# A change to a kernel

A Trainium2 kernel in Tile. Each change is traced through the code before it is run; then its result is given, and at the end why.

## The inputs

From the reference program:

~~~python
D_MODEL = 1024
BATCH = 1
SEQ = 256
DEPTH = 1
CHUNK = 64
GLA_HEADS = 4
GLA_DK = 64
GLA_DV = 128
GLA_GATE_RANK = 16
GLA_TAU = 16.0
ATT_HEADS = 8
ATT_DH = 64
IDX_HEADS = 8
IDX_DH = 32
TOPK_MAX = 256
Q_BLOCK = CHUNK
REL_BUCKETS = 32
REL_MAX_DIST = 128
N_GROUPS = 4
EXPERTS_PER_GROUP = 8
N_EXPERTS = N_GROUPS * EXPERTS_PER_GROUP
EXPERT_TOPK = 2
D_EXPERT = 128
EPS = 1e-6
GLA_QK_W = GLA_HEADS * GLA_DK
GLA_V_W = GLA_HEADS * GLA_DV
ATT_W = ATT_HEADS * ATT_DH
IDX_Q_W = IDX_HEADS * IDX_DH
SPLITS = (GLA_QK_W, GLA_QK_W, GLA_V_W, GLA_V_W, GLA_GATE_RANK, ATT_W, ATT_W, ATT_W, IDX_Q_W, IDX_DH, IDX_HEADS, D_MODEL, D_MODEL)
D_IN = 2 * GLA_QK_W + 2 * GLA_V_W + GLA_GATE_RANK + 3 * ATT_W + IDX_Q_W + IDX_DH + IDX_HEADS + 2 * D_MODEL
HEAD_DIM = 64
N_HEADS_FOX = 8
N_HEADS_DIL = 8
D_FOX = N_HEADS_FOX * HEAD_DIM
D_DIL = N_HEADS_DIL * HEAD_DIM
D_MIX = D_FOX + D_DIL
D_PROJ = 3 * D_FOX + 3 * D_DIL + N_HEADS_FOX
BLOCK = 128
ROPE_THETA = 10000.0
NEG = -1e30
def setup_inputs(seed=0):
    out = dict(first_inputs(seed))
    for name, value in second_inputs(seed + 1).items():
        if name != "x":
            out[name + "_2"] = value
    return out
def setup_inputs(seed=0):
    import zlib
    import numpy as np
    out = dict(_drawn_inputs(seed))
    spreads = {}
    factors = {'g_gla': 3.052,
     'g_q': 8.0,
     'g_k': 4.145,
     'b_re': 8.0,
     'q_norm_fox_2': 4.034,
     'q_norm_dil_2': 3.678,
     'k_norm_dil_2': 3.412,
     'out_norm_fox_2': 10.774,
     'out_norm_dil_2': 11.099,
     'b_router_group_2': 15.439,
     'b_router_expert_2': 27.009,
     'norm_ffn_2': 5.396}
    for name, (base, spread) in spreads.items():
        noise = np.random.default_rng([zlib.crc32(name.encode()), seed]).standard_normal(out[name].shape)
        drawn = base * np.exp(spread * noise) if base else spread * noise
        out[name] = jnp.asarray(drawn.astype(out[name].dtype))
    for name, factor in factors.items():
        out[name] = (out[name] * factor).astype(out[name].dtype)
    return out
~~~

## The kernel

This version passes the check below. Parts that the changes do not touch are left out, as marked.

~~~python
import math
from collections import deque
from contextlib import ExitStack
import ml_dtypes
import numpy as np
import concourse.bass as bass
import concourse.tile as tile
from concourse import mybir
from concourse._compat import with_exitstack
F32 = mybir.dt.float32
F32R = mybir.dt.float32r
BF16 = mybir.dt.bfloat16
# ... lines 13 to 17 left out
P = 128
T = 256
NT = 2
D = 1024
EPS = 1e-6
NEG = -1e30
CAP = 32
# ... lines 25 to 28 left out
WCOLS = 4096
# ... lines 30 to 36 left out
        self.at, self.parts, self.n = {}, [], 0
# ... lines 38 to 42 left out
        self.at[name] = (self.n, a.shape[1])
# ... lines 44 to 49 left out
def t5_bucket(rel):
    half, exact = 16, 8
# ... lines 52 to 61 left out
    def feat(name, shape=(8, P)):
# ... lines 63 to 82 left out
    same = (i[:, None] // 64) == (i[None, :] // 64)
# ... lines 84 to 122 left out
def two_blocks(ctx: ExitStack, tc: tile.TileContext, A: dict, at: dict, out: bass.AP):
    nc = tc.nc
    const = ctx.enter_context(tc.tile_pool(name="const", bufs=1))
    more = ExitStack()
    stream_a = ctx.enter_context(tc.tile_pool(name="stream_a", bufs=1))
    psum = ctx.enter_context(tc.tile_pool(name="psum", bufs=1, space=PSUM))
    slots = deque([(stream_a, N_STREAM)] * N_STREAM)
# ... lines 130 to 132 left out
        for _ in range(n):
            slots.insert(where, (pool, n))
    def keep_stream(where):
        pool = ctx.enter_context(tc.tile_pool(name="stream_k", bufs=1))
# ... lines 137 to 152 left out
    def open_phase(name, level="outer"):
        close_phase(level)
        pools[level] = stacks[level].enter_context(tc.tile_pool(name=name, bufs=1, side="right"))
    def bank(name="ps", bufs=4):
        return psum.tile([P, 512], F32, name=name, tag=name, bufs=bufs)
    def acc():
        return bank("acc", 4)
    def wtile(shape, dt=F32, *, tag, bufs, level=None):
        pool = const if level == "const" else pools[level or "outer"]
        return pool.tile(shape, dt, name=tag, tag=tag, bufs=bufs)
    def t4(shape, dt=F32):
        return wtile(shape, dt, tag="b4", bufs=b4[0], level="mid")
    def t5(shape, dt=F32):
        return wtile(shape, dt, tag="b5", bufs=2, level="misc")
    X = const.tile([P, NT, D], F32, name="X")
    packs = {}
    def load_pack(name, level="const"):
# ... lines 170 to 174 left out
    for tt in range(NT):
# ... lines 176 to 187 left out
    ident = con("ident")
# ... lines 189 to 195 left out
        ps = acc()
        for _ in range(n):
# ... lines 198 to 203 left out
    def wload(src, off, nk, n, step=8):
# ... lines 205 to 212 left out
    def split(v):
        n = 1
        for c in v.shape[1:]:
            n *= c
        r = []
        for tag in ("whi", "wlo"):
            t = wtile([P, 512], F32R, tag=tag, bufs=4)[:, :n]
            r.append(t if len(v.shape) == 2 else t.rearrange("p (k n) -> p k n", n=v.shape[2]))
# ... lines 221 to 223 left out
        with tc.high_priority(offset=SPLIT_AHEAD):
            turn[1] = nc.scalar.activation(r[0], v, AF.Copy)
# ... lines 226 to 235 left out
    def tok(tt):
        return slice(tt * P, (tt + 1) * P)
    def gemm_tok(ws, hT, accs, then=None):
        for k in range(8):
# ... lines 240 to 242 left out
            for w, ac in zip(ws, accs):
                wh, wl = split(w[:, k, :])
                products([(ac[tt][:, :w.shape[2]], [h[:, k, tok(tt)] for h in hT], (wh, wl), False, k == 0, k == 7, {})
                          for tt in range(NT)])
    def gemm_feat(w, hT, accs):
        for k in range(8):
            wh, wl = split(w[:, k, :])
            sl = [slice(b * P, (b + 1) * P) for b in range(4)]
            products([(accs[b // 2][:, (b % 2) * T:(b % 2 + 1) * T], (wh[:, sl[b]], wl[:, sl[b]]),
                       [h[:, k, :] for h in hT], True, k == 0 and b % 2 == 0, k == 7, {"skip_group_check": True})
                      for b in range(4)])
    def project(src, c0, ns, hT, then=None, step=8):
        ws = [wload(src, 8 * (c0 + sum(ns[:i])), 8, n, step) for i, n in enumerate(ns)]
        ac = [[acc() for _ in range(NT)] for _ in ns]
        gemm_tok(ws, hT, ac, then)
# ... lines 258 to 264 stand in the diff
        nc.vector.tensor_mul(t, y, y)
        nc.vector.tensor_mul(t, t, v)
        nc.vector.tensor_scalar(t, t, -0.5, 1.5, op0=OP.mult, op1=OP.add)
        nc.vector.tensor_mul(y, y, t)
        return y
    def token_rstd(r):
        ss = wtile([P, 2, NT], tag="ss", bufs=2)
        for c in range(2):
            for tt in range(NT):
                junk = wtile([P, 512], tag="sq", bufs=2, level="const")
                nc.scalar.activation(junk, X[:, tt, c * 512:(c + 1) * 512], AF.Square, accum_out=ss[:, c, tt:tt + 1])
        nc.vector.tensor_add(ss[:, 0], ss[:, 0], ss[:, 1])
        r.append(rsqrt_mean(ss[:, 0], NT, 1.0 / D))
    def to_feat(g):
        hi = wtile([P, 8, T], F32R, tag="aT_hi", bufs=1, level="inner")
        lo = wtile([P, 8, T], F32R, tag="aT_lo", bufs=1, level="inner")
        for kp in range(0, 8, 2):
            ps = bank()
            for tt in range(NT):
                for kk in range(2):
                    nc.tensor.transpose(ps[:, kk * T + tt * P:kk * T + (tt + 1) * P],
                                        X[:, tt, (kp + kk) * P:(kp + kk + 1) * P], ident)
            for kk in range(2):
                k = kp + kk
                s = ps[:, kk * T:(kk + 1) * T]
                nc.scalar.activation(hi[:, k, :], s, AF.Copy, scale=g[:, k:k + 1])
# ... lines 291 to 293 left out
    def scaled(dst, src, s):
        nc.scalar.activation(dst, src, AF.Copy, scale=s)
    def head_norm(ps2, rstd):
        q = t4([P, NT, 512])
        ss = wtile([P, NT, 8], tag="hss", bufs=2)
        for tt in range(NT):
            sq = wtile([P, 512], tag="sq", bufs=2, level="const")
            nc.scalar.activation(sq, ps2[tt], AF.Square, scale=rstd[:, tt:tt + 1])
            nc.vector.reduce_sum(ss[:, tt, :], sq.rearrange("p (h d) -> p h d", h=8), axis=AX.X)
        rs = rsqrt_mean(ss.rearrange("p t h -> p (t h)"), 16, 1.0 / 64)
        for tt in range(NT):
# ... lines 305 to 325 left out
        ps = bank()
# ... lines 327 to 342 left out
    def scores(tt, qT, kT, add_psum, add_sbuf, expo):
# ... lines 344 to 347 left out
        for prs in groups:
# ... lines 349 to 360 left out
            for r in range(2):
                if add_sbuf is not None:
                    add_sbuf(prob[:, r], pv[r], prs, r, tt, Kn)
                    nc.vector.reduce_max(mx[:, :, r], prob[:, r], axis=AX.X)
                else:
                    nc.vector.reduce_max(mx[:, :, r], pv[r], axis=AX.X)
            bias = expo(mx.rearrange("p n r -> p (n r)"), tt, 2 * prs[0], 2 * n)
            for s, pair in enumerate(prs):
                for r in range(2):
# ... lines 370 to 373 left out
                    done.append((h, prob, r, s))
        return tt, done, sm
    def values(scored, v):
        tt, done, sm = scored
# ... lines 378 to 380 left out
        o = bank()
        for b in range(0, len(todo), 4):
            ps = bank()
            for q, ((h, prob, r, s), kt) in enumerate(todo[b:b + 4]):
                nc.tensor.transpose(ps[:, q * P:(q + 1) * P], prob[:, r, s, tok(kt)], ident)
            pT = wtile([P, 512], tag="pT", bufs=2, level="const")
            if b % 8:
                nc.scalar.activation(pT, ps, AF.Copy)
            else:
                nc.vector.tensor_copy(pT, ps)
            for q, ((h, prob, r, s), kt) in enumerate(todo[b:b + 4]):
                nc.tensor.matmul(o[:, h * 64:(h + 1) * 64], pT[:, q * P:(q + 1) * P],
                                 v[:, kt, h * 64:(h + 1) * 64], start=kt == 0, stop=kt == tt)
        on = wtile([P, 512], tag="on", bufs=2, level="const")
        nc.vector.tensor_mul(on.rearrange("p (h d) -> p h d", h=8), o.rearrange("p (h d) -> p h d", h=8),
                             rc[:, :, None].to_broadcast([P, 8, 64]))
        return on
# ... lines 398 to 401 left out
    class Route:
        def __init__(self, g, wr, fast):
            self.fast = fast
            self.w = wtile([P, 8, 36], tag="wrg", bufs=1)
            nc.sync.dma_start(self.w.rearrange("p k n -> p (k n)"), A[wr])
            self.g = con(g)
            self.ss = wtile([P, 2, NT], tag="rss", bufs=1, level="const")
# ... lines 409 to 416 stand in the diff
                tc.keep_in_program_order(
                    nc.gpsimd.tensor_mul(self.w, self.w, self.g[:, :, None].to_broadcast([P, 8, 36])))
            xs = X[:, tt, c * 512:(c + 1) * 512]
            ps = bank()
            for k in range(4):
                nc.tensor.transpose(ps[:, k * P:(k + 1) * P], xs[:, k * P:(k + 1) * P], ident)
            h = wtile([P, 512], tag="pT", bufs=2, level="const")
            nc.vector.tensor_copy(h, ps)
            junk = wtile([P, 512], tag="sq", bufs=2, level="const")
            nc.scalar.activation(junk, xs, AF.Square, accum_out=self.ss[:, c, tt:tt + 1])
            for k in range(4):
# ... lines 428 to 437 stand in the diff
    r_ = []
    w = wload(w_in, 8 * IDX, 8, IDX_W, 2)
    load_pack("m1", "misc")
    ek = t4([P, A["ek"].shape[1]])
    packs["ek"] = ek
    nc.sync.dma_start(ek, A["ek"])
    load_pack("ck")
    before_b = const.tile([P, P], BF16, name="before_b")
    causal_b = const.tile([P, P], BF16, name="causal_b")
    relT = wtile([P, 512], tag="sq", bufs=2, level="const")
    dram = ctx.enter_context(tc.tile_pool(name="scratch", bufs=1, space=bass.MemoryType.DRAM))
    rel_d = dram.tile([8, 512], F32, name="rel_d")
    relB = wtile([P, 8, T], tag="relB", bufs=1, level="misc")
    a2 = [acc(), acc()]
# ... lines 452 to 454 left out
    ki = wtile([P, NT, 4, 32], tag="ki", bufs=1, level="misc")
    wi = wtile([P, NT, 8], tag="wi", bufs=1, level="misc")
    for tt in range(NT):
# ... lines 458 to 462 left out
    for tt in range(NT):
        ps = bank()
        for j in range(2):
            nc.tensor.transpose(ps[:, j * P:(j + 1) * P], qi[:, tt, j * P:(j + 1) * P], ident)
        nc.tensor.transpose(ps[:, 2 * P:3 * P], ki[:, tt].rearrange("p a d -> p (a d)"), ident)
        nc.scalar.activation(idxT[:, :, tok(tt)], ps[:, :3 * P].rearrange("p (j t) -> p j t", j=3), AF.Copy)
    masks = []
    for tt in range(NT):
        Kn = P * (tt + 1)
        sc = wtile([P, T], tag="score", bufs=2, level="misc")
        bk = [bank() for _ in range(4)]
        for j in range(2):
            for r in range(4):
                nc.tensor.matmul(bk[r][:, j * T:j * T + Kn], idxT[32 * r:32 * r + 32, j, tok(tt)],
# ... lines 477 to 488 left out
        for _ in range(8):
# ... lines 490 to 492 left out
        mk = wtile([P, T], BF16, tag="selmask", bufs=2, level="misc")
# ... lines 494 to 496 left out
    ps = bank()
# ... lines 498 to 509 left out
        ps = bank()
# ... lines 511 to 513 left out
    nc.gpsimd.tensor_copy(before_b, con("before"))
# ... lines 515 to 522 left out
    for tt in range(NT):
        scaled(vb[:, tt, :], a2[tt], rstd[:, tt:tt + 1])
    attT = [t4([P, 4, T], F32R) for _ in range(2)]
    for tt in range(NT):
        on = values(scores(tt, qTd, kTd, add_sel, add_rel, neg_max), vb)
# ... lines 528 to 532 left out
    for tt in range(NT):
# ... lines 534 to 537 left out
    ps = bank()
    for tt in range(NT):
# ... lines 540 to 543 left out
    for tt in range(NT):
        nc.tensor.matmul(zp[:, tt * T:(tt + 1) * T], alrT[:17, tok(tt)], con("wa2")[:17, :], start=True, stop=True)
    la = wtile([P, NT, 256], tag="la", bufs=1, level="misc")
    e = wtile([P, 512], tag="sq", bufs=2, level="const")
# ... lines 548 to 555 left out
    for tt in range(NT):
        nc.tensor.matmul(dp[:, tt * T:(tt + 1) * T], con("after"), la[:, tt, :], start=True, stop=True)
    ed = wtile([P, 512], tag="sq", bufs=2, level="const")
# ... lines 559 to 562 left out
    for tt in range(NT):
# ... lines 564 to 568 left out
        for tt in range(NT):
# ... lines 570 to 574 left out
    ps = bank()
    for pair in range(2):
        for tt in range(NT):
# ... lines 578 to 582 left out
    for tt in range(NT):
        scaled(vg[:, tt, :], a2[tt], rstd[:, tt:tt + 1])
    U = [bank() for _ in range(2)]
    for tt in range(NT):
# ... lines 587 to 604 left out
    for tt in range(NT):
# ... lines 606 to 613 left out
    for r in range(2):
        sq = wtile([P, 512], tag="sq", bufs=2, level="const")
# ... lines 616 to 622 left out
    for tt in range(NT):
        og = wtile([P, 512], tag="on", bufs=2, level="const")
# ... lines 625 to 635 left out
    for tt in range(NT):
        nc.gpsimd.tensor_mul(diag[:, tok(tt)], ident, rstd[:, tt:tt + 1].to_broadcast([P, P]))
    ps = bank()
# ... lines 639 to 661 left out
    route = Route("g_ffn", "wr1", True)
    wo.append(wload(A["w_out"], WCOLS, 8, 512))
    def xh(tt, c):
        return X[:, tt, c * 512:(c + 1) * 512]
    def mixed(b):
        ps = bank()
        s = slice(b * P, (b + 1) * P)
        for i, (w, src) in enumerate(((wg, glaT), (wa, attT))):
# ... lines 670 to 672 left out
        mm = wtile([P, 2, T], tag="on", bufs=2, level="const")
# ... lines 674 to 677 left out
        nc.scalar.activation(mh[:, b], m, AF.Copy)
        nc.vector.tensor_sub(ml[:, b], m, mh[:, b].bitcast(F32))
    def out_step(c, b, xo):
        wh, wl = split(wo[c][:, b, :])
        products([(xo[tt], (mh[:, b, tok(tt)], ml[:, b, tok(tt)]), (wh, wl), False, b == 0, b == 7, {})
                  for tt in range(NT)])
    xo = [[acc() for _ in range(NT)] for _ in range(2)]
# ... lines 685 to 687 left out
    route.room()
# ... lines 689 to 691 left out
    for b in range(8):
        out_step(1, b, xo[1])
        if b == 1:
            for tt in range(NT):
                nc.vector.tensor_add(xh(tt, 0), xh(tt, 0), xo[0][tt])
        if b == 3:
            route.part(0, 0)
        if b == 5:
            route.part(1, 0)
    for tt in range(NT):
        nc.vector.tensor_add(xh(tt, 1), xh(tt, 1), xo[1][tt])
        route.part(tt, 1)
    def moe(route, gI, br, wgate, wup, wdown, wlast, F, final, total):
        lp, ss, gI = route.lp, route.ss, con(gI)
        nc.vector.tensor_add(ss[:, 0], ss[:, 0], ss[:, 1])
        rstd = rsqrt_mean(ss[:, 0], NT, 1.0 / D)
# ... lines 708 to 716 stand in the diff
        R = range(NT)
        L, v4, eq, em, mk = (small(n, NT, c) for n, c in (("L", 36), ("v4", 4), ("eq", 4), ("em", 32), ("mk", 32)))
        gm, m4 = (small(n, NT, 1) for n in ("gm", "m4"))
        m8, mr = (small(n, NT, 8) for n in ("m8", "mr"))
        nc.gpsimd.memset(mr, 3e38)
        for tt in R:
            nc.vector.scalar_tensor_tensor(L[:, tt], lp[:, tt * 36:(tt + 1) * 36], rstd[:, tt:tt + 1], con(br),
                                           op0=OP.mult, op1=OP.add)
        nc.vector.reduce_max(gm, L[:, :, :4], axis=AX.X)
        nc.vector.tensor_tensor(eq, L[:, :, :4], gm.to_broadcast([P, NT, 4]), op=OP.is_equal)
        nc.vector.tensor_mul(eq, eq, con("rev4")[:, None, :].to_broadcast([P, NT, 4]))
        nc.vector.reduce_max(m4, eq, axis=AX.X)
        nc.vector.tensor_tensor(v4, eq, m4.to_broadcast([P, NT, 4]), op=OP.is_lt)
        nc.vector.scalar_tensor_tensor(em.rearrange("p t (g e) -> p t g e", g=4),
                                       v4[:, :, :, None].to_broadcast([P, NT, 4, 8]), NEG,
                                       L[:, :, 4:].rearrange("p t (g e) -> p t g e", g=4), op0=OP.mult, op1=OP.add)
        for tt in R:
            nc.vector.max(out=m8[:, tt], in_=em[:, tt])
        nc.vector.tensor_copy(mr[:, :, :2], m8[:, :, :2])
        for tt in R:
            nc.vector.match_replace(out=mk[:, tt], in_to_replace=mr[:, tt], in_values=em[:, tt], imm_value=-3e38)
        nc.vector.tensor_scalar(Ab, mk, -2e38, None, op0=OP.is_lt)
        pp = bank()
# ... lines 740 to 742 left out
        nc.tensor.matmul(pp[:, 32:64], ones_b, Ab[:, 0, :], start=False, stop=True)
        nc.tensor.matmul(pp[:, 64:96], ones_b, Ab[:, 0, :], start=True, stop=False)
        nc.tensor.matmul(pp[:, 64:96], ones_b, Ab[:, 1, :], start=False, stop=True)
        nc.vector.scalar_tensor_tensor(pos, Ab, -4096.0, pp[:, :64].rearrange("p (t e) -> p t e", t=2),
                                       op0=OP.mult, op1=OP.add)
# ... lines 748 to 754 stand in the diff
            return S
        keep_warm(4)
        S0 = select(0)
        n1 = F * 8 // 1024
        n2 = F // 128
        per = 2 * n1 + n2
        pieces = LAST_COLUMNS if n2 == 1 else tuple((r, 1) for r in range(n2))
        def wload_columns(c):
            w, r = stream_tile(), []
            for h, n in pieces:
                v = w[:, h * 1024:(h + n) * 1024]
                nc.sync.dma_start(v, bass.AP(tensor=wlast.tensor, offset=wlast.offset + c * P * WCOLS + h * 1024,
                                             ap=[[WCOLS, P], [1, n * 1024]]))
                r.append(v.rearrange("p (e n) -> p e n", e=4))
            return r
        def chunk(what, g, c):
            if what == 2 and g == 7:
                return wload_columns(c)
            src = (wgate, wup, wdown)[what]
            w = stream_tile()
# ... lines 775 to 780 stand in the diff
            if g < 8:
                order.append((0, g, 0))
            if g:
                order += [(2, g - 1, c) for c in range(n2)]
# ... lines 785 to 787 left out
        def fetch(n):
            while len(ready) < min(n, len(order)):
                if not final and len(ready) == len(order) - N_STREAM - 1:
                    shut_stream()
                ready.append(chunk(*order[len(ready)]))
        def take(*what):
            i = order.index(what)
# ... lines 795 to 801 stand in the diff
            nc.scalar.activation(j4[:, tt], L[:, tt, :4], AF.Exp, bias=ng[:, tt], accum_out=gs[:, tt])
            nc.scalar.activation(j8[:, tt, :2], m8[:, tt, :2], AF.Exp, bias=nm[:, tt], accum_out=den[:, tt])
            nc.scalar.activation(ex[:, tt], em[:, tt], AF.Exp, bias=nm[:, tt])
        tc.keep_in_program_order(nc.scalar.preload_act_table(AF.Silu))
        nc.vector.tensor_mul(f, gs, den)
        nc.vector.reciprocal(f, f)
        for tt in R:
            nc.vector.scalar_tensor_tensor(cw[:, tt, :, 1:], Ab[:, tt].rearrange("p (g e) -> p g e", e=4), f[:, tt],
                                           ex[:, tt].rearrange("p (g e) -> p g e", e=4), op0=OP.mult, op1=OP.mult)
            nc.vector.tensor_copy(cw[:, tt, :, 0], rstd[:, tt:tt + 1].to_broadcast([P, 8]))
        most = small("most_f", 1)
        nc.vector.reduce_max(most, pp[:, 64:96], axis=AX.X)
        most_i = wtile([P, 1], I32, tag="most", bufs=1)
        nc.vector.tensor_copy(most_i, most)
        def overflow():
# ... lines 817 to 850 stand in the diff
                        if n2 > 1:
                            v = v[:, :, :, bass.ds(s, 1)]
# ... lines 853 to 896 stand in the diff
                for i, (h, tt) in enumerate(todo):
                    nc.tensor.matmul(ps[:, kk * n:(kk + 1) * n], h[:, tt, kp + kk, :],
                                     S[:, tt].rearrange("p e s -> p (e s)"), start=i == 0, stop=i == len(todo) - 1)
            k = kp % (8 // gn)
            nc.vector.tensor_mul(XT[kp * gn // 8][:, k:k + 2, :], ps[:, :2 * n].rearrange("p (k s) -> p k s", k=2),
# ... lines 902 to 914 stand in the diff
            nc.vector.tensor_mul(sc[:, 4:8], ps[:, T + 1:T + 5], con("owner"))
            nc.vector.reduce_sum(sc[:, 1:2], sc[:, 4:8], axis=AX.X)
            nc.vector.tensor_mul(sc[:, 1:2], sc[:, 1:2], sc[:, 0:1])
            return ST, sc
        def combine(g, ST, yp, col, n):
            yh, yl = (wtile([P, 512], F32R, tag=tag, bufs=2, level="const")[:, :n] for tag in ("sq", "on"))
# ... lines 921 to 931 stand in the diff
            hid = wtile([P, n2, P], tag="on", bufs=2, level="const")
            nc.vector.scalar_tensor_tensor(hid.rearrange("s c p -> s p c"),
                                           gu[1][:, :F].rearrange("s (p c) -> s p c", c=n2), sc[:, 1:2],
# ... lines 935 to 941 stand in the diff
            nc.scalar.activation(t[:, :n2].rearrange("p c s -> p (c s)"), ps[:, :F], AF.Copy)
            return t
        def down(g, hT_, ST):
# ... lines 945 to 951 stand in the diff
                    for hf in range(2):
                        for j in range(4):
# ... lines 954 to 975 stand in the diff
                overflow()
# ... lines 977 to 989 stand in the diff
                        k = c * kn + kk
                        if i == 0 and fresh and k % 2 == 0 and k < 6:
                            gather(XT, S, k + 2)
                        for j in range(4):
                            mm = nc.tensor.matmul(gu[i][32 * j:32 * j + 32, :F],
                                             XT[k * gn // 8][:, k % (8 // gn), (g % gn) * P + 32 * j:(g % gn) * P + 32 * j + 32],
                                             w[:, j, kk * F:(kk + 1) * F], start=k == 0, stop=k == 7)
                        if i == 0 and c == 0 and kk == kn // 2 - 1 and last:
                            hT_ = turned(last[0])
                    if i == 0 and c == 0 and last:
                        down(g - 1, hT_, last[1])
# ... lines 1001 to 1006 stand in the diff
        down(7, turned(last[0]), last[1])
        if not final:
            more.close()
    moe(route, "g_ffn_i", "br1", A["w_gate"], A["w_up"], A["w_down"], A["w_last"], 128, False, 9)
# ... lines 1011 to 1017 left out
    w_in2 = A["w_in_2"]
# ... lines 1019 to 1022 left out
    def rope_tables(g):
        C = wtile([P, NT, 64], tag="ropeC", bufs=2, level="inner")
        S = wtile([P, NT, 64], tag="ropeS", bufs=2, level="inner")
        cos, sin = (con(n).rearrange("p (t d) -> p t d", t=2) for n in ("cos", "sin"))
        for hf in range(2):
# ... lines 1028 to 1030 left out
            nc.gpsimd.tensor_mul(S[:, :, hf * 32:hf * 32 + 32], sin, go)
        nc.gpsimd.tensor_scalar_mul(S[:, :, :32], S[:, :, :32], -1.0)
        return C, S
    def rope(q, g):
        C, S = rope_tables(g)
        r = t4([P, NT, 512])
        for tt in range(NT):
# ... lines 1038 to 1040 left out
            for hf in range(2):
                nc.vector.tensor_mul(u[:, :, hf * 32:hf * 32 + 32], qv[:, :, 32 - hf * 32:64 - hf * 32],
                                     S[:, tt, None, hf * 32:hf * 32 + 32].to_broadcast([P, 8, 32]))
# ... lines 1044 to 1059 left out
    for tt in range(NT):
# ... lines 1061 to 1067 left out
        junk = wtile([P, 512], tag="sq", bufs=2, level="const")
        feat_split(on, dst, tt, g)
        nc.scalar.activation(junk, on, AF.Square, accum_out=ss[:, tt:tt + 1])
    for tt in range(NT):
        on = values(scores(tt, qTr, kTr, None, add_dil, neg_max), vd)
# ... lines 1073 to 1099 left out
    nc.sync.dma_start(sel_b.rearrange("p h k -> p (h k)"), A["selrow"])
    def add_fox(o, hs, tt, Kn):
        for s, h in enumerate(hs):
            nc.tensor.matmul(o[:, s, :], sel_b[:96, h, :], cb[:96, :Kn], start=s == 0, stop=False,
                             skip_group_check=True)
        nc.tensor.matmul(o[:, :, Kn - P:Kn], ident_b, causal_b[:, None, :].to_broadcast([P, len(hs), P]),
                         start=False, stop=False, skip_group_check=True)
# ... lines 1107 to 1117 left out
    for tt in range(NT):
        scaled(va[:, tt, :], a2[tt], rstd[:, tt:tt + 1])
    wo2 = [wload(A["w_out_2"], (1 - i) * WCOLS, 4, D) for i in range(2)]
    close_phase("inner")
    route = Route("n_ffn", "wr2", False)
    open_stream(2, 3)
    foxT = [wtile([P, 4, T], F32R, tag="foxT", bufs=2) for _ in range(2)]
    fss = wtile([P, NT], tag="dss", bufs=2)
    def out_part(w, src, tts):
        xo = {(tt, c): acc() for tt in tts for c in range(2)}
        for c in range(2):
            for k in range(4):
                wh, wl = split(w[:, k, c * 512:(c + 1) * 512])
                products([(xo[tt, c], [x[:, k, tok(tt)] for x in src], (wh, wl), False, k == 0, k == 3, {})
                          for tt in tts])
        return xo
    def add_out(xo, rs):
        for (tt, c), a in xo.items():
            nc.vector.scalar_tensor_tensor(xh(tt, c), a, rs[:, tt:tt + 1], xh(tt, c), op0=OP.mult, op1=OP.add)
    on = values(scored[1], va)
    out_branch(on, foxT, fss, 1, con("gof"))
    add_out(out_part(wo2[0], dilT, (0, 1)), rsd)
# ... lines 1140 to 1146 stand in the diff
        xo = out_part(wo2[1], foxT, (tt,))
# ... lines 1148 to 1154 stand in the diff
    at = {n: (k, *v) for k, p in packs.items() for n, v in p.at.items()}
    arrays = {"x": a["x"], **{k: p.array() for k, p in packs.items()}}
    i = np.arange(P)
    sel = ((i[:, None] % 32) == np.arange(8)[None, :]) & (i[:, None] < 96)
    arrays["selrow"] = np.repeat(sel, P, 1).astype(ml_dtypes.bfloat16)
    arrays["wr1"] = router(a["w_rg"], a["w_re"].reshape(D, 32))
    arrays["wr2"] = router(a["w_router_group_2"], a["w_router_expert_2"].reshape(4, D, 8).transpose(1, 0, 2).reshape(D, 32))
    for n, k in (("w_in", 8), ("w_br_gla", 4), ("w_br_att", 4), ("w_out", 8), ("w_in_2", 8)):
        arrays[n] = by_column(a[n][0], k, LOADS[n])
# ... lines 1164 to 1171 stand in the diff
    w = a["w_down_2"][0, 28:].reshape(4, P, 4, 4, 256)
    arrays["w_last_2"] = np.ascontiguousarray(w.transpose(3, 1, 2, 0, 4)).reshape(4, P, WCOLS)
    return arrays, at
def kernel(**inputs):
    import concourse.bacc as _bacc
# ... lines 1177 to 1179 left out
    arrays, at = prepare(inputs)
    nc = _bacc.Bacc("TRN2", target_bir_lowering=False, num_devices=1)
    A = {n: nc.dram_tensor(n, v.shape, _mybir.dt.from_np(v.dtype), kind="ExternalInput").ap()
         for n, v in arrays.items()}
    out = nc.dram_tensor("out", (1, T, D), F32, kind="ExternalOutput").ap()
    with _tile.TileContext(nc) as tc:
        two_blocks(tc, A, at, out)
    r = _run(nc, [arrays], core_ids=[0])
    return r.results[0]["out"]
~~~

## The check

Each version is built for the chip and then run in the instruction-level simulator with its race detector on. The run must end, and the outputs must be finite and agree with the reference within bounds. A version can fail by a data race, a semaphore race, a deadlock, NaN or inf, wrong values, a read of memory that it has not written, or a refusal by the build. The simulator fills memory that was never written with NaN and refuses most reads of bytes that still belong to an earlier tile. Tile gives a tile its slot at its first write; tiles of one tag take their slots in the order in which the code first writes them, while other ready work may be reordered; a deadlock over slots is found when the kernel is built.

## Change 1, to the kernel above

~~~diff
--- before.py
+++ after.py
@@ -258,7 +258,7 @@
         return ac if len(ns) > 1 else ac[0]
     def rsqrt_mean(ss, n, scale):
         v, y, t = (wtile([P, 16], tag=tag, bufs=b, level="const")[:, :n]
-                   for tag, b in (("rs_v", 4), ("rs_y", 10), ("rs_t", 4)))
+                   for tag, b in (("rs_v", 2), ("rs_y", 10), ("rs_t", 2)))
         nc.vector.tensor_scalar(v, ss, scale, EPS, op0=OP.mult, op1=OP.add)
         nc.scalar.activation(y, v, AF.Ln)
         nc.scalar.activation(y, y, AF.Exp, scale=-0.5)
@@ -409,8 +409,7 @@
             self.lp, self.first = None, True
         def room(self):
             pool = more.enter_context(tc.tile_pool(name="routed", bufs=1))
-            names = ("H_hi", "H_lo") if self.fast else ("H",)
-            self.H = [pool.tile([P, NT, 8, P], F32R if self.fast else F32, name=n, tag=n, bufs=1) for n in names]
+            self.H = [pool.tile([P, NT, 8, P], F32R, name=n, tag=n, bufs=1) for n in ("H_hi", "H_lo")]
         def part(self, tt, c):
             if self.lp is None:
                 self.lp = bank()
@@ -428,10 +427,10 @@
                 nc.tensor.matmul(self.lp[:, tt * 36:(tt + 1) * 36], h[:, k * P:(k + 1) * P], self.w[:, 4 * c + k, :],
                                  start=self.first, stop=c == 1 and k == 3, skip_group_check=True)
                 self.first = False
-            xv = xs.rearrange("p (q k) -> p k q", k=8)
-            hs = [t[:, tt, :, c * 64:(c + 1) * 64] for t in self.H]
-            nc.scalar.activation(hs[0], xv, AF.Copy)
             if self.fast:
+                xv = xs.rearrange("p (q k) -> p k q", k=8)
+                hs = [t[:, tt, :, c * 64:(c + 1) * 64] for t in self.H]
+                nc.scalar.activation(hs[0], xv, AF.Copy)
                 nc.gpsimd.tensor_sub(hs[1], xv, hs[0].bitcast(F32))
     w_in = A["w_in"]
     hT = to_feat(con("g_mix"))
@@ -708,9 +707,10 @@
         open_phase("moe")
         if len(slots) < total:
             open_stream(total - len(slots), len(slots))
-        H = route.H
-        def small(name, *shape):
-            return wtile([P, *shape], tag=name, bufs=1)
+        H = route.H if route.fast else [X.rearrange("p t (k c) -> p t k c", k=8)]
+        one = 2 if route.fast else 1
+        def small(name, *shape, of=None):
+            return wtile([P, *shape], tag=of or name, bufs=1)
         cw = wtile([P, NT, 8, 5], tag="cw", bufs=1)
         pos = wtile([P, NT, 32], tag="pos", bufs=1)
         Ab = wtile([P, NT, 32], BF16, tag="Ab", bufs=1)
@@ -748,7 +748,7 @@
         gn = 2 if route.fast else 1
         def select(q):
             n = 4 * gn
-            S = wtile([P, NT, n, CAP], F32R if route.fast else F32, tag="S", bufs=2)
+            S = wtile([P, NT, n, CAP], F32R if route.fast else F32, tag="S", bufs=one)
             for tt in R:
                 nc.vector.tensor_tensor(S[:, tt], pos[:, tt, n * q:n * q + n, None].to_broadcast([P, n, CAP]),
                                         con("iota")[:, None, :].to_broadcast([P, n, CAP]), op=OP.is_equal)
@@ -775,6 +775,8 @@
             nc.sync.dma_start(w, bass.AP(tensor=src.tensor,
                                          offset=src.offset + (g * src.shape[1] + c) * P * WCOLS,
                                          ap=[[WCOLS, P], [1, WCOLS]]))
+            if what == 2 and n2 > 1:
+                return [w[:, c_ * 1024:(c_ + 1) * 1024].rearrange("p (e n) -> p e n", e=4) for c_ in range(n2)]
             return w.rearrange("p (e n) -> p e n", e=4)
         order = []
         for g in range(9):
@@ -795,7 +797,7 @@
             fetch(i + 1)
             return ready[i]
         ng, nm, gs, den, f = (small(n, NT, 1) for n in ("ng", "nm", "gs", "den", "f"))
-        j4, j8, ex = (small(n, NT, c) for n, c in (("j4", 4), ("j8", 8), ("ex", 32)))
+        j4, j8, ex = (small(n, NT, c, of=o) for n, c, o in (("j4", 4, "v4"), ("j8", 8, "mr"), ("ex", 32, "mk")))
         nc.vector.tensor_scalar_mul(ng, gm, -1.0)
         nc.vector.tensor_scalar_mul(nm, m8[:, :, 0:1], -1.0)
         for tt in R:
@@ -817,34 +819,35 @@
             count = nc.values_load(most_i[0:1, 0:1], min_val=0, max_val=T,
                                    skip_runtime_bounds_check_because="at most one slot for each token")
             with tc.If(count > CAP):
-                over = wtile([P, NT, 32], tag="over", bufs=1)
+                over = wtile([P, 512], tag="on", bufs=2, level="const")[:, :64].rearrange("p (t e) -> p t e", t=NT)
                 nc.vector.tensor_scalar(over, pos, float(CAP - 4096) - 0.5, None, op0=OP.is_gt)
                 for tt in R:
                     ov = over[:, tt].rearrange("p (g e) -> p g e", e=4)
                     nc.vector.tensor_mul(ov, ov, cw[:, tt, :, 1:])
                     nc.vector.tensor_scalar_mul(over[:, tt], over[:, tt], rstd[:, tt:tt + 1])
-                XD = [wtile([P, 4, T], tag="XT", bufs=2) for _ in range(2)]
-                for kp in range(0, 8, 2):
-                    ps = bank()
-                    h = H[0][:, :, kp:kp + 2, :]
-                    if len(H) > 1:
-                        h = wtile([P, 512], tag="sq", bufs=2, level="const").rearrange("p (t k c) -> p t k c", t=2, k=2)
-                        nc.vector.tensor_add(h, H[0][:, :, kp:kp + 2, :].bitcast(F32), H[1][:, :, kp:kp + 2, :].bitcast(F32))
-                    for kk in range(2):
-                        for tt in R:
-                            nc.tensor.transpose(ps[:, kk * T + tt * P:kk * T + (tt + 1) * P], h[:, tt, kk], ident)
-                    for kk in range(2):
-                        k = kp + kk
-                        nc.vector.tensor_scalar_mul(XD[k // 4][:, k % 4, :], ps[:, kk * T:(kk + 1) * T], gI[:, k:k + 1])
                 W = [wtile([P, 512], tag=tag, bufs=2, level="const") for tag in ("sq", "sq", "pT", "pT")]
                 hs = wtile([P, 512], tag="on", bufs=2, level="const")[:, :P]
-                hT_ = wtile([P, T], tag="ST", bufs=3)
+                hT_ = wtile([P, T], tag="ST", bufs=1 + one)
                 ce = wtile([P, NT], tag="ce", bufs=1)
                 kn = 1024 // F
                 m = min(kn, 4)
                 def part(w, flat, off, ap):
                     nc.gpsimd.dma_start(w, bass.AP(tensor=flat.tensor, offset=flat.offset + off, ap=ap))
-                def hidden_part(g, j, s):
+                def turned_in(tts, XD):
+                    for kp in range(0, 8, 2):
+                        ps = misc()
+                        h = H[0][:, :, kp:kp + 2, :]
+                        if len(H) > 1:
+                            h = wtile([P, 512], tag="sq", bufs=2, level="const").rearrange("p (t k c) -> p t k c", t=2, k=2)
+                            nc.vector.tensor_add(h, H[0][:, :, kp:kp + 2, :].bitcast(F32),
+                                                 H[1][:, :, kp:kp + 2, :].bitcast(F32))
+                        n = len(tts) * P
+                        for kk in range(2):
+                            for i, tt in enumerate(tts):
+                                nc.tensor.transpose(ps[:, kk * n + i * P:kk * n + (i + 1) * P], h[:, tt, kk], ident)
+                        for kk in range(2):
+                            nc.vector.tensor_scalar_mul(XD(kp + kk), ps[:, kk * n:(kk + 1) * n], gI[:, kp + kk:kp + kk + 1])
+                def hidden_part(g, j, s, tts, XD):
                     for i, src in enumerate((wgate, wup)):
                         v = src[bass.ds(g, 1)].rearrange("g c p (e k s f) -> (g c p) e k s f", e=4, k=kn, f=P)
                         v = v[:, bass.ds(j, 1)]
@@ -853,44 +856,56 @@
                         for k in range(0, 8, m):
                             part(W[2 * i + k // 4][:, k % 4 * P:(k % 4 + m) * P].rearrange("p (k f) -> p k f", k=m),
                                  v, (k // kn) * P * WCOLS + k % kn * F, [[WCOLS, P], [F, m], [1, P]])
-                    for tt in R:
-                        pg = bank()
+                    for i, tt in enumerate(tts):
+                        pg = misc()
                         for q in range(2):
                             for k in range(8):
-                                nc.tensor.matmul(pg[:, q * P:(q + 1) * P], XD[k // 4][:, k % 4, tok(tt)],
+                                nc.tensor.matmul(pg[:, q * P:(q + 1) * P], XD(k)[:, i * P:(i + 1) * P],
                                                  W[2 * q + k // 4][:, k % 4 * P:(k % 4 + 1) * P],
                                                  start=k == 0, stop=k == 7)
                         nc.scalar.activation(hs, pg[:, :P], AF.Silu, scale=rstd[:, tt:tt + 1])
                         nc.vector.scalar_tensor_tensor(hs, hs, ce[:, tt:tt + 1], pg[:, P:2 * P],
                                                        op0=OP.mult, op1=OP.mult)
-                        pt = bank()
+                        pt = held[2] if final else bank()
                         nc.tensor.transpose(pt[:, :P], hs, ident)
                         nc.vector.tensor_copy(hT_[:, tok(tt)], pt[:, :P])
-                    v = wdown[bass.ds(g, 1)].rearrange("g c (s p) (e n) -> g c s p e n", s=n2, e=4)
-                    v = v[:, :, :, :, bass.ds(j, 1)]
                     if n2 > 1:
-                        v = v[:, :, bass.ds(s, 1)]
-                    for c in range(2):
-                        for r in range(n2):
-                            n = P // n2
-                            part(W[c][r * n:(r + 1) * n], v, r * (n // n2) * WCOLS + c * 512,
-                                 [[WCOLS, n // n2], [P * WCOLS, n2], [1, 512]] if n2 > 1
-                                 else [[WCOLS, P], [1, 512]])
-                    for tt in R:
+                        v = wdown[bass.ds(g, 1)].rearrange("g q (s p) (c e n) -> g q s p c e n", s=n2, c=n2, e=4)
+                        v = v[:, :, bass.ds(s, 1), :, :, bass.ds(j, 1)]
+                        for q in range(4):
+                            part(W[q // 2][:, q % 2 * 256:q % 2 * 256 + 256], v, q * P * WCOLS,
+                                 [[WCOLS, P // n2], [1024, n2], [1, 256]])
+                    else:
+                        v = wdown[bass.ds(g, 1)].rearrange("g c p (e n) -> (g c p) e n", e=4)[:, bass.ds(j, 1)]
                         for c in range(2):
-                            py = bank()
-                            nc.tensor.matmul(py, hT_[:, tok(tt)], W[c], start=True, stop=True)
-                            nc.vector.tensor_add(xh(tt, c), xh(tt, c), py)
-                with tc.For_i(0, 8, 1) as g:
-                    with tc.For_i(0, 4, 1) as j:
-                        nc.vector.tensor_copy(ce, over[:, :, bass.ds(g * 4 + j, 1)].rearrange("p t o -> p (t o)"))
-                        if n2 > 1:
-                            with tc.For_i(0, n2, 1) as s:
-                                hidden_part(g, j, s)
-                        else:
-                            hidden_part(g, j, 0)
+                            part(W[c], v, c * 512, [[WCOLS, P], [1, 512]])
+                    for tt in tts:
+                        for c in range(2):
+                            if final:
+                                nc.tensor.matmul(total_[tt][c], hT_[:, tok(tt)], W[c], start=False, stop=True,
+                                                 skip_group_check=True)
+                            else:
+                                py = bank()
+                                nc.tensor.matmul(py, hT_[:, tok(tt)], W[c], start=True, stop=True)
+                                nc.vector.tensor_add(xh(tt, c), xh(tt, c), py)
+                for tts in ((0, 1),) if route.fast else ((0,), (1,)):
+                    if route.fast:
+                        xd = [wtile([P, 4, T], tag="XT", bufs=2) for _ in range(2)]
+                        XD = lambda k: xd[k // 4][:, k % 4]
+                    else:
+                        xd = wtile([P, 8, P], tag="XT", bufs=1)
+                        XD = lambda k: xd[:, k]
+                    turned_in(tts, XD)
+                    with tc.For_i(0, 8, 1) as g:
+                        with tc.For_i(0, 4, 1) as j:
+                            nc.vector.tensor_copy(ce, over[:, :, bass.ds(g * 4 + j, 1)].rearrange("p t o -> p (t o)"))
+                            if n2 > 1:
+                                with tc.For_i(0, n2, 1) as s:
+                                    hidden_part(g, j, s, tts, XD)
+                            else:
+                                hidden_part(g, j, 0, tts, XD)
         def gather(XT, S, kp):
-            ps = bank()
+            ps = misc(gn == 1)
             n = gn * P
             for kk in range(2):
                 todo = [(h, tt) for tt in R for h in H]
@@ -902,13 +917,13 @@
                                  gI[:, kp:kp + 2, None].to_broadcast([P, 2, n]))
         def scatter(g, S):
             es = slice(4 * (g % gn), 4 * (g % gn) + 4)
-            ps = bank()
+            ps = misc()
             for tt in R:
                 nc.tensor.transpose(ps[:, tok(tt)], S[:, tt, es].rearrange("p e s -> p (e s)").bitcast(F32), ident)
             for tt in R:
                 nc.tensor.matmul(ps[:, T:T + 5], S[:, tt, es].rearrange("p e s -> p (e s)").bitcast(F32),
                                  cw[:, tt, g], start=tt == 0, stop=tt == NT - 1)
-            ST = wtile([P, T], F32R, tag="ST", bufs=3)
+            ST = wtile([P, T], F32R, tag="ST", bufs=1 + one)
             nc.scalar.activation(ST, ps[:, :T], AF.Copy)
             sc = wtile([P, 8], tag="sc", bufs=3)
             nc.vector.tensor_copy(sc[:, 0:1], ps[:, T:T + 1])
@@ -921,11 +936,16 @@
             nc.scalar.activation(yh, yp[:, :n], AF.Copy)
             nc.vector.tensor_sub(yl, yp[:, :n], yh.bitcast(F32))
             for tt in R:
-                ps = bank()
+                if final:
+                    ps = total_[tt][col // 512][:, col % 512:col % 512 + n]
+                else:
+                    ps = bank()[:, :n]
                 for i, y in enumerate((yh, yl)):
-                    nc.tensor.matmul(ps[:, :n], ST[:, tok(tt)], y, start=i == 0, stop=i == 1)
+                    nc.tensor.matmul(ps, ST[:, tok(tt)], y, start=i == 0 and (not final or (g == 0 and col % 512 == 0)),
+                                     stop=i == 1, skip_group_check=final)
                 xs = X[:, tt, col:col + n]
-                nc.vector.tensor_add(xs, xs, ps[:, :n])
+                if not final or g == 7:
+                    nc.vector.tensor_add(xs, xs, ps)
                 if final and g == 7:
                     (nc.scalar if col >= 768 else nc.gpsimd).dma_start(out[0, tok(tt), col:col + n], xs)
         def hidden(gu, sg, sc):
@@ -935,7 +955,7 @@
                                            sg[:, :F].rearrange("s (p c) -> s p c", c=n2), op0=OP.mult, op1=OP.mult)
             return hid
         def turned(hid):
-            ps = bank()
+            ps = misc()
             for c in range(n2):
                 nc.tensor.transpose(ps[:, c * P:(c + 1) * P], hid[:, c, :], ident)
             t = wtile([P, 4, P], tag="pT", bufs=2, level="const")
@@ -945,7 +965,15 @@
             def step(yp, j, c, w):
                 js = slice(32 * j, 32 * j + 32)
                 nc.tensor.matmul(yp[js], hT_[:, c, js], w, start=c == 0, stop=c == n2 - 1)
-            if g < 7:
+            if n2 > 1:
+                for q in range(4):
+                    w = take(2, g, q)
+                    yp = down_room()
+                    for c in range(n2):
+                        for j in range(4):
+                            step(yp[:, :256], j, c, w[c][:, j])
+                    combine(g, ST, yp, q * 256, 256)
+            elif g < 7:
                 yp = [acc() for _ in range(2)]
                 for c in range(n2):
                     w = take(2, g, c)
@@ -954,22 +982,29 @@
                             step(yp[hf], j, c, w[:, j, hf * 512:(hf + 1) * 512])
                 for hf in range(2):
                     combine(g, ST, yp[hf], hf * 512, 512)
-            elif n2 == 1:
+            else:
                 for (h, n), w in zip(pieces, take(2, g, 0)):
                     yp = acc()
                     for j in range(4):
                         step(yp[:, :256 * n], j, 0, w[:, j])
                     combine(g, ST, yp, h * 256, 256 * n)
-            else:
-                for q in range(4):
-                    w = take(2, g, q)
-                    yp = acc()
-                    for c in range(n2):
-                        for j in range(4):
-                            step(yp[:, :256], j, c, w[c][:, j])
-                    combine(g, ST, yp, q * 256, 256)
         kn = 1024 // F
         last = None
+        total_ = [[acc() for _ in range(2)] for _ in R] if final else None
+        held = [bank() for _ in range(4)] if final else None
+        turn_ = [0]
+        def misc(half=False):
+            if not final:
+                return bank()
+            if not half:
+                return held[3]
+            turn_[0] ^= 256
+            return held[3][:, turn_[0]:turn_[0] + 256]
+        def down_room():
+            if not final:
+                return acc()
+            turn_.append(256 - turn_.pop() if len(turn_) > 1 else 0)
+            return held[2][:, turn_[1]:turn_[1] + 256]
         S_next = S0
         for g in range(8):
             if g == 4:
@@ -977,13 +1012,13 @@
             fresh = g % gn == 0
             if fresh:
                 S = S_next
-                XT = [wtile([P, 8 // gn, gn * P], tag="XT", bufs=2) for _ in range(gn)]
+                XT = [wtile([P, 8 // gn, gn * P], tag="XT", bufs=one) for _ in range(gn)]
                 gather(XT, S, 0)
-            if g % gn == gn - 1 and g < 7:
+            if route.fast and g % gn == gn - 1 and g < 7:
                 S_next = select((g + 1) // gn)
             gu = []
             for i in range(2):
-                gu.append(acc())
+                gu.append(held[i] if final else acc())
                 for c in range(n1):
                     w = take(i, g, c)
                     for kk in range(kn):
@@ -1001,6 +1036,8 @@
                 if i == 0:
                     with tc.issue_after(mm.ins):
                         ST, sc = scatter(g, S)
+                    if not route.fast and g < 7:
+                        S_next = select(g + 1)
                     sg = wtile([P, 512], tag="sq", bufs=2, level="const")
                     nc.scalar.activation(sg[:, :F], gu[0][:, :F], AF.Silu, scale=sc[:, 0:1])
             last = (hidden(gu, sg, sc), ST)
@@ -1140,7 +1177,6 @@
     on = values(scored[0], va)
     out_branch(on, foxT, fss, 0, con("gof"))
     close_phase("mid")
-    route.room()
     open_stream(1, len(slots))
     for tt in (1, 0):
         rsf = rsqrt_mean(fss[:, tt:tt + 1], 1, 1.0 / 512)
@@ -1148,7 +1184,7 @@
         for c in range(2):
             nc.vector.scalar_tensor_tensor(xh(tt, c), xo[tt, c], rsf, xh(tt, c), op0=OP.mult, op1=OP.add)
             route.part(tt, c)
-    moe(route, "n_ffn_i", "br2", A["w_gate_2"], A["w_up_2"], A["w_down_2"], A["w_last_2"], 512, True, 10)
+    moe(route, "n_ffn", "br2", A["w_gate_2"], A["w_up_2"], A["w_down_2"], A["w_last_2"], 512, True, 10)
 def prepare(inputs):
     a = {k: np.ascontiguousarray(v) for k, v in inputs.items()}
     packs = tables(a)
@@ -1164,8 +1200,14 @@
     arrays["w_out_2"] = np.concatenate([by_column(h, 4, (D,)) for h in a["w_out_2"].reshape(2, 512, D)], 1)
     for x in ("", "_2"):
         for n in ("w_gate", "w_up", "w_down"):
-            w = a[n + x].reshape(8, 4, P, -1, 1024)
-            arrays[n + x] = np.ascontiguousarray(w.transpose(0, 3, 2, 1, 4)).reshape(8, -1, P, WCOLS)
+            w = a[n + x]
+            if x and n == "w_down":
+                w = w.reshape(8, 4, P, 4, 4, 256).transpose(0, 4, 2, 3, 1, 5)
+            else:
+                if x:
+                    w = w.reshape(32, 8, P, -1).swapaxes(1, 2)
+                w = w.reshape(8, 4, P, -1, 1024).transpose(0, 3, 2, 1, 4)
+            arrays[n + x] = np.ascontiguousarray(w).reshape(8, -1, P, WCOLS)
     w = a["w_down"][0, 28:].reshape(4, P, D)
     arrays["w_last"] = np.concatenate([w[:, :, h * 256:(h + n) * 256].transpose(1, 0, 2).reshape(P, -1)
                                        for h, n in LAST_COLUMNS], 1)[None]
~~~

### Trace

1. Hunks in order.
- `rsqrt_mean`: `rs_v` and `rs_t` go from 4 slots to 2.
- `room`: always builds `H_hi` and `H_lo`; `part` copies into `H` only when `fast`.
- `moe`: the slow route's `H` becomes a view of `X`; `one` is 2 (fast) or 1.
- `S`: bufs `one`.
- `chunk`: down weights for `n2 > 1` become four views `[P, 4, 256]`.
- `j4`, `j8`, `ex` take the tags `v4`, `mr`, `mk`.
- `overflow`: `over` moves to tag `on`; new `turned_in`; new PSUM sources; for `final` it accumulates into `total_`.
- `gather`, `scatter`, `turned`: `misc()` replaces `bank()`; `ST` bufs `1 + one`.
- `combine`: for `final` it accumulates in `total_` and adds to `X` only at `g == 7`.
- `down`: a new `n2 > 1` branch over `q`.
- `total_` takes four `acc` banks, `held` four `ps` banks.
- `XT` bufs `one`; the slow `select` moves after `scatter`.
- The second `route.room()` is removed; the gain becomes `n_ffn`; `prepare` lays out the `_2` weights anew.

2. Two slots for `rs_v` and `rs_t`. Both tiles die inside one call; only `y` (10 slots) is returned. Each call's readers precede the next call's writes in the code, so slots free in turn.

3. PSUM slots in the final `moe` (F = 512, n1 = n2 = 4, kn = 2, gn = 1). `held` needs all four `ps` slots, including those of `lp` and `pp`. `lp` is last read when `L` is formed; `pp` is last read by `reduce_max(most, pp[:, 64:96])`. Neither read depends on a `held` tile. `total_` needs the four `acc` slots, whose `xo` readers precede `moe`. Inside the loop, every printed `bank()` or `acc()` sits behind `not final`. The body of `keep_warm(4)` is mostly left out; it takes an `acc()` before `total_` is first written. No cycle appears.

4. Order of `g = 0` on `held[3]`. `turn_[0]` starts at 0, so `gather(XT, S, 0)` gets columns 256:512, `kp = 2` gets 0:256, `kp = 4` gets 256:512, `kp = 6` gets 0:256. Each writes `ps[:, kk*128:(kk+1)*128]` with `start=i == 0` and `stop` after two matmuls. Does one `start` wipe an open group? The Trainium skill, "PSUM — Partial Sum Buffer", says the first-matmul flag clears the written bits of the bank on the written quadrants, not the data. Matmuls run in program order, and each group of two closes before the next opens, so earlier columns keep finished sums.

5. `scatter` writes `held[3][:, 0:256]` and `256:261` after the gathers; `turned` for `g - 1` writes all 512 columns at `c == 0, kk == 0`, after the `kp = 2` gather was emitted together with its `tensor_mul` reader. Every writer follows the previous reader in the code, and all are accesses to one tile, which Tile orders, with different engines on one bank serialised. `ps[:, :2 * n]` is 256 wide and fits the half view.

6. `down_room`. First call: the condition sees `len(turn_) == 1`, appends 0, columns 0:256. Second: pops 0, appends 256. Third: pops 256, appends 0. `step` writes `yp[js]` for `j` in 0..3, one quadrant each, `start=c == 0`. The groups sit in separate quadrants and finish at `c == 3` before the next `q` starts, so alternating halves loses nothing.

7. `total_` accumulation. For `g = 0, q = 0`: `col = 0`, `start` true on `yh`, bits of the bank cleared, columns 0:256 written, `yl` adds. For `q = 1`: `col % 512 = 256`, no `start`; bits there are clear, so `yh` overwrites and `yl` adds. `q = 2, 3` repeat this on `total_[tt][1]`. For `g = 1..7` all bits are set and every matmul adds. Each `total_` tile owns its bank, so no other `start` touches it. At `g = 7` the DVE reads columns 0:256 and later `q = 1` writes 256:512 of that tile, a same-bank pair that Tile serialises.

8. `H` as a view of `X`. Does a gather read `X` after it changed? `X` is written only at `g == 7` in `combine`, called from `down(7, ...)` after the loop; the last gather is at `g = 7`, `k = 4`. The final overflow path no longer writes `X`. The operand `h[:, tt, k, :]` is a contiguous F32 SBUF slice with F32 `S`.

9. Feature order. The view gives feature `k*128 + c`. The weights `[32, 1024, 512]` are reshaped to `[32, k, p, f]`, swapped to `[32, p, k, f]`, then to `[8, 4, P, 4, 1024]`: chunk `c` holds `k = 2c, 2c+1`, matching `k = c*kn + kk`, and row `p` is feature `k*128 + p`. `gI[:, kp:kp+2]` must then hold gain `k*128 + p`; `n_ffn` is the same constant that `Route` multiplies into router weights used with transposes of `xs[:, k*P:(k+1)*P]`, index `4*c + k`, which is that order. The table itself is left out.

10. Down weights. `[g, e, p, c, q, 256]` goes to `[g, q, p, c, e, 256]`, hidden row `4p + c`. `hidden` writes `hid[s, c, p]` from index `(p c)`, and `w[c][:, j]` is `[P, 256]`. These agree. For `g == 7`, `w_last_2` gives `[q, p, c, e, n]`, the same order, and `wload_columns` returns a like list.

11. Single slots. `S`: `select(g + 1)` follows all readers of `S(g)`, the gathers and `scatter(g)`. `XT(g+1)` is first written by a DVE op that waits on the `gu[1]` matmuls of `g`, which need nothing later. `ST` with 2 slots: `ST(g+1)` reuses that of `g - 1`, last read in `down(g - 1)` during iteration `g`. `gu[0]` is read by the Silu before reuse, `gu[1]` by `hidden`. `j4`, `j8`, `ex` follow the last reads of `v4`, `mr`, `mk`, with equal shapes.

12. Overflow at `g == 4`. Tag `on` (2 slots) needs `over` and `hs` together, yet `hid(3)` would be live if `last` were pending; likewise, in the final `moe`, `ST(3)` with `hT_` fills both `ST` slots. The lines before `overflow()` are left out. The passing code takes both `sq` and both `pT` slots for `W`, and `hs` on `on`. If `hid(3)` is live across the block, `over`, `hs` and `hid(3)` are three tiles on two slots. `hid(3)` is read by `turned` after the block, so that would be a build-time cycle. Checking the numbering: old lines 971 to 976 run `kn`, `last`, `S_next`, `for g`, `if g == 4:`, `overflow()` with no room for a flush, since line 976 is `overflow()` directly after the hunk ending at `if g == 4:`. So `hid(3)`, made at the end of `g = 3`, is read only in `g = 4`, after the block.

13. Following step 12. `over` is written first in the block and read in every `For_i` trip by `tensor_copy(ce, over...)`; `hs` is written inside those trips. The block is scheduled as one unit, and the transposes of `turned(last[0])` write a `ps` bank after the block's own `ps` banks in the code, so `turned` cannot free `hid(3)` in time: `hid(3)` holds one slot, `over` the second, and `hs` waits on either. `over` frees only at the loop's end, which needs `hs`. Before the change `over` had its own tag, leaving exactly two. This arises already in the first `moe`, whether or not the branch is taken.

14. Forecast. Steps 2 to 11 close. The three live tiles on tag `on` should leave `hs` without a slot at build time, before any simulation; a deadlock is expected.

Verdict before the run: it deadlocks (chance of passing: 14 in 100).

### Result

The version deadlocked.

~~~text
DeadlockException: Deadlock detected!
Tile on_3163 (needed by I-3162, BassTileConditionalBlock from kernel.py::821) is waiting for a slot of tag 'on' (without tag= or offset=, a tile's tag is its name) of pool 'const' (bufs=2); only 1 of that tag's slots is held (by on_3153), but this control-flow block can't start until as many are free as its body uses.
Tile w_3730 (needed by I-3731, InstDMACopy from kernel.py::775) is waiting for a slot of tag 'w' (without tag= or offset=, a tile's tag is its name) of pool 'stream_k' (bufs=1); all of that tag's slots are held by w_3314.
Tile w_3767 (needed by I-3768, InstDMACopy from kernel.py::775) is waiting for a slot of tag 'w' (without tag= or offset=, a tile's tag is its name) of pool 'stream_a' (bufs=5); all of that tag's slots are held by w_3384, w_3473, w_3513, w_3562, w_3681.
If the tiles on a line above must be live at the same time, raise bufs= for their tag or give some of them another tag.
  line 1227, in kernel: with _tile.TileContext(nc) as tc:
~~~

## Trying a fix

Steps 12 and 13 found it: `on_3163` of block I-3162 lacks room because `on_3153`, the pending `hid`, holds one of two `on` slots and `over` plus `hs` need two. The `w` lines follow. `over` needs a dead slot elsewhere: `em`, equal in shape, last read by the `ex` activations.

~~~diff
--- before.py
+++ after.py
@@ -820,5 +820,5 @@
                                    skip_runtime_bounds_check_because="at most one slot for each token")
             with tc.If(count > CAP):
-                over = wtile([P, 512], tag="on", bufs=2, level="const")[:, :64].rearrange("p (t e) -> p t e", t=NT)
+                over = wtile([P, NT, 32], tag="em", bufs=1)
                 nc.vector.tensor_scalar(over, pos, float(CAP - 4096) - 0.5, None, op0=OP.is_gt)
                 for tt in R:
~~~

The block now asks tag `on` for one slot, for `hs`, beside the pending `hid`. The `em` slot is free because every printed reader comes before `overflow()`, and no space is added. The weight tiles can then be released by their matmuls. The remaining risk is a second fault in the final `moe`, which the message does not reach: one `XT` slot, two `ST` slots, or the held banks. By the code these close, so a pass is more likely. Chance of passing: 77 in 100.

The patched version passed the check.

The run confirms that one `on` slot is enough for the block, that `em` is free by then, and that the final `moe` builds and agrees with the reference (it was not run on a chip). It does not show that the overflow body executes with these inputs. The patch cures the fault and keeps the rest of the change: `over` still needs no tag of its own. No other printed place needs the same repair.

## Why change 1 failed

The deciding rule comes from the message: a control-flow block "can't start until as many are free as its body uses". The pending `hid` is freed only by `turned(last[0])`, which comes after `overflow()` in iteration `g = 4`. With `bufs=2` that leaves 2 − 1 = 1 slot against a body that uses 2.

Before the change `over` had its own tag `over`, so the body asked tag `on` for one slot, for `hs`.

On a chip. The build stops while the instructions are being ordered, so no program exists and nothing reaches a chip.

The trace in hindsight. Steps 12 and 13 decided it. One detail of step 13 is false: "`over` the second, and `hs` waits on either". The block never starts, so `over` never gets a slot. Step 14 repeats the slip when it leaves only `hs` without one: the message reports the whole block waiting at its start. Step 12 is also wrong that "The lines before `overflow()` are left out": the diff prints them, and the count in the same step uses them. In step 3, the `acc()` calls in `down` sit in the branches for `n2 == 1`, not behind `not final`; with F = 512 the final `moe` does not reach them, so the conclusion stands. Steps 3 (`keep_warm`) and 9 (the `n_ffn` table) rested on left-out lines; the patched version's pass settles both in the simulator.

To carry over. When a tile inside a control-flow block, such as a `tc.If` body, is given a shared tag, count the slots of that tag the body uses and add the tiles of that tag still live across the block that the body does not use; the sum must not exceed `bufs`.
